# A change to a kernel

A Trainium2 kernel in raw Bass. Each change is traced through the code before it is run; then its result is given, and at the end why.

## The inputs

From the reference program:

~~~python
D_MODEL = 1024
BATCH = 1
SEQ = 1024
DEPTH = 1
HEAD_DIM = 64
CONV_WIDTH = D_MODEL // 2
CONV_K = 3
N_Q_HEADS = (D_MODEL // 2) // HEAD_DIM
N_KV_HEADS = 2
Q_PER_KV = N_Q_HEADS // N_KV_HEADS
ATTN_WIDTH = N_Q_HEADS * HEAD_DIM
KV_WIDTH = N_KV_HEADS * HEAD_DIM
MIX_WIDTH = CONV_WIDTH + ATTN_WIDTH
IN_WIDTH = 3 * CONV_WIDTH + ATTN_WIDTH + 2 * KV_WIDTH
WINDOW = 128
BLOCK = 128
N_BUCKETS = 32
MAX_DISTANCE = 128
N_EXPERTS = 32
TOP_K = 4
D_FF = D_MODEL
SWIGLU_LIMIT = 7.0
SWIGLU_ALPHA = 1.702
MOE_BLOCK = 128
EPS = 1e-5
kernel_name = "hymba_conv_swa_sink_t5_moe_block"
_drawn_inputs = setup_inputs
def setup_inputs(seed: int = 0) -> dict:
    key = jax.random.key(seed)
    ks = jax.random.split(key, 20)
    f32 = jnp.float32
    nrm = lambda k, shape, s: jax.random.normal(k, shape, f32) * s
    return {
        "x": nrm(ks[0], (BATCH, SEQ, D_MODEL), 1.0),
        "norm_mix": 1.0 + nrm(ks[1], (DEPTH, D_MODEL), 0.02),
        "w_in": nrm(ks[2], (DEPTH, D_MODEL, IN_WIDTH), D_MODEL ** -0.5),
        "b_in": nrm(ks[3], (DEPTH, IN_WIDTH), 0.02),
        "conv_w": nrm(ks[4], (DEPTH, CONV_K, CONV_WIDTH), CONV_K ** -0.5),
        "q_norm": 1.0 + nrm(ks[5], (DEPTH, HEAD_DIM), 0.02),
        "k_norm": 1.0 + nrm(ks[6], (DEPTH, HEAD_DIM), 0.02),
        "sinks": nrm(ks[7], (DEPTH, N_Q_HEADS), 1.0),
        "rel_bias": nrm(ks[8], (N_BUCKETS, N_Q_HEADS), 0.1),
        "out_norm_conv": 1.0 + nrm(ks[9], (DEPTH, CONV_WIDTH), 0.02),
        "out_norm_attn": 1.0 + nrm(ks[10], (DEPTH, ATTN_WIDTH), 0.02),
        "w_out": nrm(ks[11], (DEPTH, MIX_WIDTH, D_MODEL), MIX_WIDTH ** -0.5),
        "b_out": nrm(ks[12], (DEPTH, D_MODEL), 0.02),
        "norm_ffn": 1.0 + nrm(ks[13], (DEPTH, D_MODEL), 0.02),
        "w_router": nrm(ks[14], (DEPTH, D_MODEL, N_EXPERTS), D_MODEL ** -0.5),
        "b_router": nrm(ks[15], (DEPTH, N_EXPERTS), 0.01),
        "w1": nrm(ks[16], (DEPTH, N_EXPERTS, D_MODEL, 2 * D_FF), D_MODEL ** -0.5),
        "b1": nrm(ks[17], (DEPTH, N_EXPERTS, 2 * D_FF), 0.02),
        "w2": nrm(ks[18], (DEPTH, N_EXPERTS, D_FF, D_MODEL), D_FF ** -0.5),
        "b2": nrm(ks[19], (DEPTH, N_EXPERTS, D_MODEL), 0.02),
    }
def setup_inputs(seed=0):
    import zlib
    import numpy as np
    out = dict(_drawn_inputs(seed))
    spreads = {}
    factors = {'sinks': 5.325, 'b1': 6.852, 'b2': 7.921}
    for name, (base, spread) in spreads.items():
        noise = np.random.default_rng([zlib.crc32(name.encode()), seed]).standard_normal(out[name].shape)
        drawn = base * np.exp(spread * noise) if base else spread * noise
        out[name] = __import__('jax').numpy.asarray(drawn.astype(out[name].dtype))
    for name, factor in factors.items():
        out[name] = (out[name] * factor).astype(out[name].dtype)
    return out
~~~

## The kernel

This version passes the check below. Parts that the changes do not touch are left out, as marked.

~~~python
from contextlib import ExitStack
import numpy as np
import concourse.bass as bass
from concourse import mybir
ALU = mybir.AluOpType
ACT = mybir.ActivationFunctionType
F32 = mybir.dt.float32
BF16 = mybir.dt.bfloat16
I32 = mybir.dt.int32
U32 = mybir.dt.uint32
AX_X = mybir.AxisListType.X
P = 128
D = 1024
S = 1024
NB = S // P
KD = D // P
CW = 512
CC = CW // P
HD = 64
NH = 8
HALF = NH // 2
NKV = 2
AW = NH * HD
KVW = NKV * HD
# ... lines 25 to 28 left out
NE = 32
# ... lines 30 to 40 left out
PW = 256
# ... lines 42 to 46 left out
C_ID, C_TRI, C_IOTA, C_ONES, C_E, C_PART, C_TOK, C_HOT = 0, 128, 256, 512, 640, 672, 673, 721
# ... lines 48 to 74 left out
    def __init__(self, sem, unit=1, credit=0):
        self.sem, self.unit, self.credit = sem, unit, credit
# ... lines 77 to 79 left out
class Steps:
    def __init__(self, sem, per):
        self.sem, self.per, self.n = sem, per, 0
    def did(self, ins):
        ins.then_inc(self.sem, 1)
        self.n += 1
    def value(self, t):
        return t * self.per + self.n
# ... lines 88 to 91 left out
def head_of(s):
    return HALF * (s // HALF) + 2 * (s % 2) + s % HALF // 2
def mixer(nc, x_rows, out_rows, h2_rows, rel_rows, norm_mix, w_in, b_in, conv_w, q_norm, k_norm, sinks,
          rel_bias, out_norm_conv, out_norm_attn, w_out, b_out, norm_ffn, w_router, b_router, const,
          cst, tri_b, ones_b, picked, gates, before):
    ident = cst[:, C_ID:C_ID + P]
    with ExitStack() as ctx:
        def sb(name, shape, dt=F32):
            return ctx.enter_context(nc.sbuf_tensor(name, shape, dt))
        def ps(name, shape):
            return ctx.enter_context(nc.psum_tensor(name, shape, F32))
        all_sems = []
        def sem(name):
            all_sems.append(ctx.enter_context(nc.semaphore(name)))
            return all_sems[-1]
        credited = []
        def event(name, unit=1, credit=0):
            e = Event(sem(name), unit, credit)
            if credit:
                credited.append(e)
            return e
        w_in_sb = sb("w_in_sb", [P, KD, IN_W])
        w_out_sb = sb("w_out_sb", [P, KD, D])
        w_router_sb = sb("w_router_sb", [P, KD, NE])
        norm_ffn_row = sb("norm_ffn_row", [P, D])
# ... lines 117 to 121 left out
        attn_g_col = vectors[:, 36:40]
        q_norm_col = vectors[:, 40:41]
        k_norm_col = vectors[:, 41:42]
        b_qkv_row = sb("b_qkv_row", [P, AW + 2 * KVW])
        b_out_row = sb("b_out_row", [P, D])
        b_router_row = sb("b_router_row", [P, NE])
        q_scale_col = sb("q_scale_col", [P, 1])
        sink_row = sb("sink_row", [P, NH])
        rel_bias_sb = sb("rel_bias_sb", [NBUCKET, NH])
# ... lines 131 to 141 stand in the diff
        qk_sq = sb("qk_sq", [P, AW + KVW])
        qn = sb("qn", [P, AW])
        kn = sb("kn", [P, NKV, 2, HD])
        qT = sb("qT", [P, NH // 2, P])
        kT = sb("kT", [P, NKV, 2, P])
        v_keys = sb("v_keys", [P, 2, KVW])
        conv_u = sb("conv_u", [P, 2, P])
        conv_x = sb("conv_x", [P, CC, P + 2])
        conv_t = sb("conv_t", [P, 3, P])
        conv_y = sb("conv_y", [P, CC, P])
# ... lines 152 to 164 stand in the diff
        best_i = sb("best_i", [P, 8], U32)
        hot = sb("hot", [P, TOP_K, NE])
        hot_g = sb("hot_g", [P, TOP_K, NE])
        used = [0]
# ... lines 169 to 171 left out
        ss_x, ms_x, rstd_x = cols(1), cols(1), cols(1)
        ss_qk, ms_qk, rstd_qk = cols(NH + NKV), cols(NH + NKV), cols(NH + NKV)
        top, neg_top, sink_gap, sink_exp = cols(NH), cols(NH), cols(NH), cols(NH)
        row_sum, denom, rdenom = cols(NH), cols(NH), cols(NH)
        ss_ca, ms_ca, rstd_ca = cols(2), cols(2), cols(2)
        ss_f, ms_f, rstd_f = cols(1), cols(1), cols(1)
# ... lines 178 to 181 left out
        conv_ss = sb("conv_ss", [P, P])
        ps_q = ps("ps_q", [P, 512])
        ps_kv = ps("ps_kv", [P, 512])
        ps_c = ps("ps_c", [P, 2, 512])
        ps_s = ps("ps_s", [P, 2048])
# ... lines 187 to 192 stand in the diff
        qkv_w_loaded = [sem(f"qkv_w_loaded{i}") for i in range(2)]
        conv_w_loaded = [sem(f"conv_w_loaded{c}") for c in range(CC)]
        out_w_loaded = sem("out_w_loaded")
        cleared = sem("buffers_cleared")
# ... lines 197 to 207 left out
        x_squared = event("x_squared")
# ... lines 209 to 216 left out
        v_ready = event("v_ready")
# ... lines 218 to 222 left out
        conv_done = [event(f"conv_done{c}") for c in range(CC)]
        u_ready = [event(f"u_ready{c}") for c in range(CC)]
        conv_out = [event(f"conv_out{c}", 1, 1) for c in range(CC)]
        conv_squared = event("conv_squared")
        conv_scaled = event("conv_scaled")
        conv_summed = event("conv_summed")
        qk_turned = event("qk_turned")
        k_shifted = event("k_shifted")
        qT_ready = event("qT_ready")
        scored = [event(f"scored_{i}") for i in ("first", "second")]
# ... lines 233 to 246 stand in the diff
        res_loaded = event("res_loaded", 16)
        res_biased = event("res_biased")
        conv_mixed = event("conv_mixed")
        attn_mixed = event("attn_mixed")
        x1_ready = event("x1_ready", 1, 1)
        x1_squared = event("x1_squared")
# ... lines 253 to 258 left out
        parts_read = event("parts_read")
        conv_joined = event("conv_joined")
        routed = event("routed")
        logits_read = event("logits_read", 1, 1)
# ... lines 263 to 269 stand in the diff
        ctx.callback(clear_sems, nc, all_sems)
        block = ctx.enter_context(nc.Block())
        early = [
            (rel_const, const[:, C_HOT:C_W]),
            (rel_bias_sb[:], rel_bias),
            (sink_row[:], sinks[0].partition_broadcast(P)),
            (cst[:], const[:, 0:C_HOT]),
            (vector_rows[0:8, :], norm_mix.rearrange("o (k p) -> (o k) p", p=P)),
# ... lines 278 to 284 stand in the diff
            (vector_rows[41:42, HD:P], k_norm),
        ]
        late = [
# ... lines 288 to 293 left out
        def wait(eng, e, t):
            eng.wait_ge(e.sem, e.of(t))
        @block.sync
        def _(sp):
            w_rows = w_in[0].rearrange("(k p) n -> p k n", p=P)
            sp.dma_start(x_in[:], x_rows[0:P, :]).then_inc(x_loaded.sem, 16)
            for dst, src in early:
                sp.dma_start(dst, src).then_inc(early_loaded, 16)
            for i in range(2):
                part = slice(i * KD // 2, (i + 1) * KD // 2)
                sp.dma_start(w_in_sb[:, part, QKV0:IN_W], w_rows[:, part, QKV0:IN_W]).then_inc(qkv_w_loaded[i], 16)
            sp.dma_start(b_qkv_row[:], b_in[0, QKV0:IN_W].partition_broadcast(P)).then_inc(qkv_b_loaded, 16)
            sp.wait_ge(rel_made, 1)
            sp.dma_start(rel_rows, rel_row).then_inc(rel_stored, 16)
            def load_conv_w(c):
                for j in range(3):
                    first = j * CW + c * P
                    sp.dma_start(w_in_sb[:, :, first:first + P], w_rows[:, :, first:first + P]).then_inc(conv_w_loaded[c], 16)
            load_conv_w(0)
            sp.wait_ge(rel_stored, 16)
            slanted = bass.AP(tensor=rel_rows.tensor, offset=0, ap=[[1, P], [REL_W, NH], [1, 2 * P]])
            sp.dma_start(probs[:], slanted).then_inc(bias_loaded, 16)
            for c in range(1, CC):
# ... lines 317 to 323 stand in the diff
            def load_residual(t):
                wait(sp, x1_ready, t - 1)
                sp.dma_start(x_res[:], x_rows[bass.ds(t * P, P), :]).then_inc(res_loaded.sem, 16)
            with sp.Fori(0, NB - 1) as t:
# ... lines 328 to 331 left out
        def _(pool):
# ... lines 333 to 336 left out
            nc.gpsimd.memset(v_keys[:], 0.0).then_inc(cleared, 1)
# ... lines 338 to 341 left out
            def rsqrt(mean, t, src, dst, done):
                wait(pool, mean, t)
                nc.gpsimd.tensor_tensor(dst, src, minus_half[:, 0:src.shape[1]], ALU.pow).then_inc(done.sem, 1)
# ... lines 345 to 348 left out
            def add_taps_pool(t, c):
# ... lines 350 to 354 left out
                pool.wait_ge(pstep.sem, pstep.value(t))
                pstep.did(nc.gpsimd.tensor_tensor(conv_t[:, 1, :], conv_t[:, 2, :], conv_t[:, 1, :], ALU.add))
                pool.wait_ge(pstep.sem, pstep.value(t))
                nc.gpsimd.tensor_tensor(conv_t[:, 2, :], conv_t[:, 1, :], conv_t[:, 0, :], ALU.add).then_inc(tapped[c].sem, 1)
            def one_block(t, more, first=False):
# ... lines 360 to 362 left out
                if first:
                    wait(pool, biased[1], t)
                    nc.gpsimd.tensor_tensor(bias_all[:, :, 0:P], bias_prev[:],
                                            cst[:, C_ONES:C_ONES + P].unsqueeze(1).broadcast_to([P, NH, P]),
                                            ALU.mult).then_inc(bias_switched, 1)
                add_taps_pool(t, 3)
                for i in range(CC):
                    wait(pool, conv_out[i], t)
                wait(pool, conv_mixed, t - 1)
                nc.gpsimd.tensor_tensor(conv_s[:], conv_y[:], conv_g_col.unsqueeze(2).broadcast_to([P, CC, P]),
# ... lines 373 to 384 left out
                one_block(t, True)
            one_block(NB - 1, False)
        @block.scalar
# ... lines 388 to 394 stand in the diff
                wait(act, qk_ready, n)
                nc.scalar.activation(qk_sq[:], qk[:], ACT.Square).then_inc(qk_squared.sem, 1)
            def add_u_bias(t, c):
                wait(act, conv_done[c], t)
                if c < 2:
                    wait(act, conv_out[c + 2], t - 1)
                else:
# ... lines 402 to 407 stand in the diff
            square_qk(0)
            act.wait_ge(scale_made, 1)
# ... lines 410 to 416 stand in the diff
                nc.scalar.activation(kT[:, :, 1, :], ps_s[:, 512:512 + 2 * P].rearrange("p (v k) -> p v k", v=2),
# ... lines 418 to 439 stand in the diff
                for i in range(2):
                    wait(act, h2_turned[i], t)
                    nc.scalar.copy(h2T[:, 4 * i:4 * i + 4, :], ps_s[:, 512 * i:512 * i + 512].rearrange(
                        "p (k q) -> p k q", k=4)).then_inc(h2T_ready[i].sem, 1)
                wait(act, parts_routed, t)
                nc.scalar.copy(route_parts[:], ps_parts).then_inc(parts_read.sem, 1)
# ... lines 446 to 448 left out
                nc.scalar.activation(exp4, best[:, 0:TOP_K], ACT.Exp, bias=neg_best,
                                     accum_out=sum4).then_inc(best_exped.sem, 1)
# ... lines 451 to 455 left out
        def _(dve):
            def mean(ss, ms, width):
                return nc.vector.tensor_scalar(ms, ss, 1.0 / width, EPS, ALU.mult, ALU.add)
            def x_to_mean(n):
                wait(dve, x_squared, n)
                mean(ss_x, ms_x, D).then_inc(x_mean.sem, 1)
            def read_hT(n, i):
                wait(dve, x_turned[i], n)
                nc.vector.tensor_tensor(hT[:, 4 * i:4 * i + 4, :],
                                        ps_c[:, i, :].rearrange("p (k q) -> p k q", k=4),
                                        norm_mix_col[:, 4 * i:4 * i + 4].unsqueeze(2).broadcast_to([P, 4, P]),
                                        ALU.mult).then_inc(hT_ready[i].sem, 1)
            def read_qkv(n):
# ... lines 469 to 473 left out
                nc.vector.tensor_copy(v_keys[:, 0, :], v_keys[:, 1, :]).then_inc(v_shifted.sem, 1)
                wait(dve, v_shifted, n)
                nc.vector.tensor_tensor(v_keys[:, 1, :], ps_kv[:, KVW:2 * KVW], b_qkv_row[:, AW + KVW:],
                                        ALU.add).then_inc(v_ready.sem, 1)
            def norm_qk(n):
# ... lines 479 to 482 left out
                mean(ss_qk, ms_qk, HD).then_inc(qk_mean.sem, 1)
# ... lines 484 to 492 left out
            def gate_input(t, c):
                wait(dve, conv_done[c], t)
                wait(dve, u_ready[c], t)
                nc.vector.scalar_tensor_tensor(out=conv_x[:, c, 2:], in0=ps_c[:, c % 2, P:2 * P],
                                               scalar=b_in_col[:, CC + c:CC + c + 1], in1=conv_u[:, c % 2, :],
                                               op0=ALU.add, op1=ALU.mult).then_inc(gated[c].sem, 1)
            def add_taps(t, c):
                wait(dve, gated[c], t)
                then_wait(t, nc.vector.tensor_scalar(conv_t[:, 0, :], conv_x[:, c, 2:], conv_w_col[:, 2, c:c + 1],
                                                     None, ALU.mult))
                then_wait(t, nc.vector.scalar_tensor_tensor(
                    out=conv_t[:, 1, :], in0=conv_x[:, c, 1:P + 1], scalar=conv_w_col[:, 1, c:c + 1],
                    in1=conv_t[:, 0, :], op0=ALU.mult, op1=ALU.add))
                nc.vector.scalar_tensor_tensor(
                    out=conv_t[:, 2, :], in0=conv_x[:, c, 0:P], scalar=conv_w_col[:, 0, c:c + 1],
                    in1=conv_t[:, 1, :], op0=ALU.mult, op1=ALU.add).then_inc(tapped[c].sem, 1)
            def gate_output(t, c):
                wait(dve, tapped[c], t)
                nc.vector.scalar_tensor_tensor(out=conv_y[:, c, :], in0=ps_c[:, c % 2, 0:P], scalar=b_in_col[:, c:c + 1],
                                               in1=conv_t[:, 2, :], op0=ALU.add, op1=ALU.mult).then_inc(conv_out[c].sem, 1)
            def then_wait(t, ins):
                vstep.did(ins)
                dve.wait_ge(vstep.sem, vstep.value(t))
            def add_bias(t, i):
                part = slice(i * HALF, (i + 1) * HALF)
                nc.vector.tensor_tensor(probs[:, part, :], ps_heads[:, part, :], bias_all[:, part, :],
                                        ALU.add).then_inc(biased[i].sem, 1)
            def find_top(t, i):
                part = slice(i * HALF, (i + 1) * HALF)
                then_wait(t, nc.vector.tensor_tensor(top[:, part], denom[:, part], sink_slots[:, part], ALU.max))
# ... lines 523 to 528 stand in the diff
            nc.vector.tensor_copy(sink_slots[:].rearrange("p (g b a) -> p g b a", g=2, b=2),
                                  sink_row[:].rearrange("p (g a b) -> p g b a", g=2, b=2)).then_inc(slots_made, 1)
            nc.vector.tensor_copy(rel_bias_slots[:].rearrange("p (g b a) -> p g b a", g=2, b=2),
                                  rel_bias_sb[:].rearrange("p (g a b) -> p g b a", g=2, b=2)).then_inc(slots_made, 1)
            dve.wait_ge(rel_summed, 1)
            nc.vector.tensor_tensor(rel_row, ps_s[0:NH, 0:REL_W], rel_const[0:NH, REL_W:2 * REL_W],
                                    ALU.add).then_inc(rel_made, 1)
            dve.wait_ge(vectors_turned, 1)
            nc.vector.tensor_copy(vectors[:], ps_s[:, 512:554]).then_inc(vectors_ready, 1)
# ... lines 538 to 544 left out
            nc.vector.tensor_copy(bias_prev[:], ps_heads[:, :, 0:P]).then_inc(bias_flipped, 1)
            nc.vector.tensor_copy(bias_all[:, :, P:2 * P], ps_heads[:, :, P:2 * P]).then_inc(bias_flipped, 1)
            dve.wait_ge(bias_flipped, 2)
            nc.vector.tensor_copy(tri_b[:], cst[:, C_TRI:C_TRI + P])
            nc.vector.tensor_copy(ones_b[:], cst[:, C_ONES:C_ONES + P])
# ... lines 550 to 605 stand in the diff
                wait(dve, conv_mixed, t)
# ... lines 607 to 612 stand in the diff
                wait(dve, attn_mixed, t)
                nc.vector.scalar_tensor_tensor(out=x1[:], in0=ps_s[:, D:2 * D], scalar=rstd_ca[:, 1:2],
                                               in1=x1[:], op0=ALU.mult, op1=ALU.add).then_inc(x1_ready.sem, 1)
                if more:
                    read_hT(t + 1, 1)
                wait(dve, x1_squared, t)
                mean(ss_f, ms_f, D).then_inc(f_mean.sem, 1)
                wait(dve, f_rstd, t)
                nc.vector.scalar_tensor_tensor(out=h2[:], in0=x1[:], scalar=rstd_f, in1=norm_ffn_row[:],
# ... lines 622 to 633 left out
                then_wait(t, nc.vector.tensor_tensor(
                    hot[:], cst[:, C_E:C_E + NE].unsqueeze(1).broadcast_to([P, TOP_K, NE]),
                    best_f[:, 0:TOP_K].unsqueeze(2).broadcast_to([P, TOP_K, NE]), ALU.is_equal))
                then_wait(t, nc.vector.tensor_reduce(picked[:, bass.ds(t, 1), :].rearrange("p o e -> p (o e)"),
                                                     hot[:].rearrange("p k e -> p e k"), AX_X, ALU.max))
# ... lines 639 to 642 left out
                then_wait(t, nc.vector.reciprocal(rsum4, sum4))
                then_wait(t, nc.vector.tensor_scalar(gate4, exp4, rsum4, None, ALU.mult))
                then_wait(t, nc.vector.tensor_tensor(hot_g[:], hot[:], gate4.unsqueeze(2).broadcast_to([P, TOP_K, NE]),
# ... lines 646 to 654 left out
        def _(pe):
# ... lines 656 to 659 left out
            def project_q(n):
                for k in range(KD):
# ... lines 662 to 664 left out
                    pe.matmul(ps_q[:], hT[:, k, :], w_in_sb[:, k, QKV0:QKV0 + AW], start=(k == 0), stop=(k == KD - 1))
            def project_kv(n, ks=range(KD)):
                for k in ks:
                    last = pe.matmul(ps_kv[:, 0:2 * KVW], hT[:, k, :], w_in_sb[:, k, QKV0 + AW:IN_W],
# ... lines 669 to 671 left out
            def route_quarters(t):
                for r in range(2):
                    wait(pe, h2T_ready[r], t)
                    for g in range(4):
                        k = 4 * r + g
                        last = pe.matmul(ps_parts[g * NE:(g + 1) * NE, :], w_router_sb[:, k, :], h2T[:, k, :],
                                         start=(r == 0), stop=(r == 1), tile_position=(0, g * NE))
                last.then_inc(parts_routed.sem, 1)
            def project_conv(t, c, parts=range(3)):
                pe.wait_ge(conv_w_loaded[c], 48)
                for j in parts:
                    for k in range(KD):
                        first = j * CW + c * P
                        last = pe.matmul(ps_c[:, c % 2, j * P:(j + 1) * P], w_in_sb[:, k, first:first + P],
# ... lines 686 to 706 stand in the diff
                      start=True, stop=True).then_inc(rel_summed, 1)
            pe.transpose(ps_s[:, 512:554], vector_rows, ident[0:42, 0:42]).then_inc(vectors_turned, 1)
            wait(pe, x_normed, 0)
# ... lines 710 to 715 left out
            for i in range(4):
                last = pe.matmul(ps_s[:, i * 512:(i + 1) * 512], rel_const[:, 2 * REL_W:], probs[:, 2 * i:2 * i + 2, :].rearrange(
                    "p h k -> p (h k)"), start=True, stop=True)
# ... lines 719 to 725 stand in the diff
                    pe.transpose(ps_s[:, i * P:(i + 1) * P], qn[:, i * P:(i + 1) * P], ident)
                for i in range(NKV):
# ... lines 728 to 735 stand in the diff
                    h = head_of(s)
                    a = HD * (h % 2)
                    last = pe.matmul(ps_heads[:, s, :], qT[a:a + HD, h // 2, :],
                                     kT[a:a + HD, h // (NH // NKV), :, :].rearrange("p j k -> p (j k)"),
# ... lines 740 to 781 stand in the diff
                    project_q(t + 1)
                wait(pe, h2_ready, t)
                for i in range(2):
                    for k in range(4 * i, 4 * i + 4):
                        last = pe.transpose(ps_s[:, k * P:(k + 1) * P], h2[:, k * P:(k + 1) * P], ident)
# ... lines 787 to 794 left out
                last = pe.matmul(ps_route, route_parts[:], cst[:, C_STACK:C_STACK + NE], start=True, stop=True)
# ... lines 796 to 799 left out
def experts(nc, h2_rows, out_rows, w1, b1, w2, b2, cst, tri_b, ones_b, picked, gates, before):
    ident = cst[:, C_ID:C_ID + P]
    ones = cst[:, C_ONES:C_ONES + P]
# ... lines 803 to 806 left out
    with ExitStack() as ctx:
        def sb(name, shape, dt=F32):
            return ctx.enter_context(nc.sbuf_tensor(name, shape, dt))
        def ps(name, shape):
            return ctx.enter_context(nc.psum_tensor(name, shape, F32))
        def sem(name):
            return ctx.enter_context(nc.semaphore(name))
        credited = []
        def event(name, unit=1, credit=0):
            e = Event(sem(name), unit, credit)
            if credit:
                credited.append(e)
            return e
        def wait(eng, e, t):
            eng.wait_ge(e.sem, e.of(t))
# ... lines 822 to 867 left out
        earlier = sb("earlier", [P, P])
        order = sb("order", [P, P], BF16)
        ends = sb("ends", [1, len(SIZES)], I32)
        ended, started, first, held, size, past = (sb(n, [P, 1]) for n in ("ended", "started", "first", "held", "size", "past"))
# ... lines 872 to 889 left out
        rstep = Steps(sem("routing_step"), 0)
# ... lines 891 to 955 left out
        def _(sp):
            def load_pieces(i, e):
                w, first = (w1, 2 * i * PW) if 2 * i < P1 else (w2, (2 * i - P1) * PW)
                src = w[0, e, :, first:first + 2 * PW].rearrange("o (k p) f -> p (o k) f", p=P)
                sp.dma_start(w_slot[:, i, :, :], src).then_inc(w_loaded[i].sem, 16)
            sp.wait_ge(pool_moved.sem, 32)
            sp.wait_ge(rows_moved.sem, 16)
            wide, narrow_jobs = job_counts(sp)
            with sp.If(wide > 0):
                with sp.Fori(0, wide) as q:
                    e = expert_of(sp, q)
                    for i in range(LOADS):
                        wait(sp, w_used[i], q - 1)
                        load_pieces(i, bass.ds(e, 1))
            with sp.If(narrow_jobs > 0):
                with sp.Fori(0, narrow_jobs) as t:
                    q = t + wide
                    e = expert_of(sp, q)
                    for i in range(LOADS):
                        wait(sp, w_used[i], q - 1)
                        load_pieces(i, bass.ds(e, 1))
                        if i == W1_LOADS - 1:
                            wait(sp, hid_read[W1_LOADS - 1], t - 1)
                            src = b1[0, bass.ds(e, 1), :].rearrange("o f -> (o f)")
                            sp.dma_start(b1_row[:], src.partition_broadcast(P)).then_inc(b1_loaded.sem, 16)
                    wait(sp, out_read[1], t - 1)
                    src = b2[0, bass.ds(e, 1), :].rearrange("o f -> (o f)")
                    sp.dma_start(b2_row[:], src.partition_broadcast(P)).then_inc(b2_loaded.sem, 16)
        @block.gpsimd
        def _(pool):
            pool.dma_start(y_rows[0:NE, 0, :], b1[0, :, 0:D]).then_inc(pool_moved.sem, 16)
            pool.dma_start(y_rows[0:NE, 1, :], b1[0, :, D:2 * D]).then_inc(rows_moved.sem, 16)
# ... lines 988 to 1006 left out
            def get(done, i, n):
                nc.gpsimd.indirect_dma_start(
                    out=x_got[0:n, i, :], out_offset=None, in_=h2_rows,
                    in_offset=bass.IndirectOffsetOnAxis(ap=idx_next[0:n, i:i + 1], axis=0)).then_inc(done.sem, 16)
# ... lines 1011 to 1052 left out
        def _(act):
            nc.scalar.copy(iota_b[:], cst[:, C_IOTA:C_IOTA + CAP]).then_inc(counters_copied, 1)
            nc.scalar.copy(entry[:, :, 0], cst[:, C_TOK:C_TOK + NB]).then_inc(counters_copied, 1)
            nc.scalar.copy(entry[:, :, 1], cst[:, C_TOK + NB:C_TOK + 2 * NB]).then_inc(counters_copied, 1)
            for bank in ps_flat:
                nc.scalar.activation(bank, cst[:, 0:2 * CAP], ACT.Copy, scale=0.0).then_inc(units_cleared, 1)
            act.wait_ge(biases_read, 3)
            def wide_job(q):
                e = expert_of(act, q)
                wait(act, unit_read[PIECES - 1], q - 1)
                nc.scalar.copy(b2_cur[:], b2T[:, :, bass.ds(e, 1)].rearrange("p m o -> p (m o)")).then_inc(b2_ready.sem, 1)
# ... lines 1064 to 1068 left out
                for p in range(P1, PIECES):
                    wait(act, unit_done[p], q)
                    for u in range(2):
                        m = 2 * (p - P1) + u
                        last = nc.scalar.activation(yT[:, m, :], ps_unit[p % RING][:, u, :], ACT.Identity,
                                                    bias=b2_cur[:, m:m + 1])
# ... lines 1075 to 1092 left out
        def _(dve):
            v = nc.vector
            def then_wait(ins):
                rstep.did(ins)
                dve.wait_ge(rstep.sem, rstep.n)
# ... lines 1098 to 1105 left out
            def read_list(t):
# ... lines 1107 to 1112 left out
                v.tensor_reduce(gate_next[:], list_sb[:, :, 2:5], AX_X, ALU.add).then_inc(gate_summed.sem, 1)
            then_wait(v.scalar_tensor_tensor(out=token[:], in0=cst[:, C_TOK:C_TOK + NB], scalar=32.0,
# ... lines 1115 to 1123 left out
            then_wait(v.tensor_scalar(limits[:, 0, :], cst[:, C_IOTA:C_IOTA + last_size], float(SIZE_STEP), float(SIZES[0]),
                                      ALU.mult, ALU.add))
            then_wait(v.tensor_scalar(marks[:], cst[:, C_IOTA:C_IOTA + len(SIZES)], float(P),
# ... lines 1127 to 1140 left out
            then_wait(v.tensor_scalar(first[:], started[:], job, -float(CAP), ALU.subtract, ALU.mult))
            then_wait(v.scalar_tensor_tensor(out=junk_e[:, 2, :], in0=cst[:, C_E:C_E + NE], scalar=ended[:], in1=counts[:],
                                             op0=ALU.is_equal, op1=ALU.mult, accum_out=held[:]))
            then_wait(v.tensor_scalar(past[:], ended[:], NE - 0.5, 4096.0, ALU.is_gt, ALU.mult))
            then_wait(v.scalar_tensor_tensor(out=limits[:, 1, :], in0=limits[:, 0, :], scalar=first[:],
                                             in1=held[:].broadcast_to([P, last_size]), op0=ALU.add, op1=ALU.is_lt,
                                             accum_out=size[:]))
# ... lines 1148 to 1153 left out
            v.tensor_copy(fields[:, 2:3], first[:]).then_inc(fields_cast, 1)
            then_wait(v.tensor_tensor(other[:], counts[:].unsqueeze(1).broadcast_to([P, NB, NE]), rank[:], ALU.subtract))
            then_wait(v.tensor_tensor(other[:], other[:], token[:].unsqueeze(2).broadcast_to([P, NB, NE]), ALU.add))
# ... lines 1157 to 1162 left out
            v.tensor_scalar(order[:], cst[:, C_IOTA:C_IOTA + P], order_rank[:], None, ALU.is_equal).then_inc(order_ready, 1)
# ... lines 1164 to 1203 left out
            turned = ps_flat[0].rearrange("p (j u e) -> p j u e", u=2, e=NE)
            b1_units = b1T[:].rearrange("p (j u) e -> p j u e", u=2)
            v.tensor_copy(b1_units[:, :, 0, :], turned[:, :, 0, :]).then_inc(biases_read, 1)
            v.tensor_scalar(b1_units[:, :, 1, :], turned[:, :, 1, :], 1.0, None, ALU.add).then_inc(biases_read, 1)
# ... lines 1208 to 1244 left out
            def read_narrow_list(t):
# ... lines 1246 to 1250 left out
                v.tensor_reduce(gate_next[:, 0:1], list_sb[:, 0, 2:5], AX_X, ALU.add).then_inc(gate_summed.sem, 1)
# ... lines 1252 to 1313 left out
        def _(pe):
# ... lines 1315 to 1330 left out
            def piece(q, p, n):
# ... lines 1332 to 1335 left out
                first = p % 2 * PW
# ... lines 1337 to 1401 left out
            def biases():
                pe.wait_ge(pool_moved.sem, 32)
                pe.wait_ge(rows_moved.sem, 16)
                for m in range(2 * P1):
                    first = (m // 2) * PW + m % 2
# ... lines 1407 to 1443 left out
def program(nc, x, norm_mix, w_in, b_in, conv_w, q_norm, k_norm, sinks, rel_bias, out_norm_conv,
# ... lines 1445 to 1449 left out
    with ExitStack() as ctx:
        cst = ctx.enter_context(nc.sbuf_tensor("cst", [P, C_HOT], F32))
# ... lines 1452 to 1455 left out
        before = ctx.enter_context(nc.sbuf_tensor("before", [P, NB + 1, NE], BF16))
# ... lines 1457 to 1480 left out
~~~

## The check

Each version is built for the chip and then run in the instruction-level simulator with its race detector on. The run must end, and the outputs must be finite and agree with the reference within bounds. A version can fail by a data race, a semaphore race, a deadlock, NaN or inf, wrong values, a read of memory that it has not written, or a refusal by the build. The simulator fills memory that was never written with NaN and refuses most reads of bytes that still belong to an earlier tile.

## Change 1, to the kernel above

~~~diff
--- before.py
+++ after.py
@@ -131,11 +131,9 @@
         rel_bias_slots = sb("rel_bias_slots", [NBUCKET, NH])
         sink_slots = sb("sink_slots", [P, NH])
         minus_half = sb("minus_half", [P, NH + NKV])
-        bias_prev = sb("bias_prev", [P, NH, P])
         bias_all = sb("bias_all", [P, NH, 2 * P])
         x_in = sb("x_in", [P, D])
         x_res = sb("x_res", [P, D])
-        junk = sb("junk", [P, D])
         xn = sb("xn", [P, D])
         hT = sb("hT", [P, KD, P])
         qk = sb("qk", [P, AW + KVW])
@@ -152,13 +150,16 @@
         conv_sq = sb("conv_sq", [P, CC, P])
         conv_s = sb("conv_s", [P, CC, P])
         probs = sb("probs", [P, NH, 2 * P])
-        pT = sb("pT", [P, 2, 2 * P])
-        attn = sb("attn", [P, AW])
+        pT = sb("pT", [P, 2, 2, HALF * P])
+        diag = sb("diag", [P, NH, P])
+        attn_ss = sb("attn_ss", [P, P])
         attnT = sb("attnT", [P, CC, P])
         x1 = sb("x1", [P, D])
         h2 = sb("h2", [P, D])
         h2T = sb("h2T", [P, KD, P])
         small = sb("small", [P, 160])
+        bias_prev = h2[:].rearrange("p (h q) -> p h q", h=NH)
+        attn_sq = qk_sq[:, 0:AW].rearrange("p (c q) -> p c q", c=CC)
         rel_const = x1[:, 0:2 * REL_W + P]
         vector_rows = h2[0:42, 0:P]
         rel_row = h2T[:].rearrange("p k q -> p (k q)")[0:NH, 0:REL_W]
@@ -187,6 +188,7 @@
         ps_heads = ps_s[:].rearrange("p (h k) -> p h k", h=NH)
         ps_route = ps_s[:, 1024:1024 + NE]
         ps_parts = ps_s[:, 1536:1536 + P]
+        ps_turned = [[ps_q[:], ps_kv[:]], [ps_s[:, 1024:1536], ps_s[:, 1536:2048]]]
         early_loaded = sem("early_loaded")
         late_loaded = sem("late_loaded")
         qkv_b_loaded = sem("qkv_b_loaded")
@@ -233,14 +235,14 @@
         biased = [event(f"biased_{i}") for i in ("first", "second")]
         bias_switched = sem("bias_switched")
         neg_ready = [event(f"neg_ready_{i}") for i in ("first", "second")]
-        exped = [event(f"exped{h}") for h in range(NH)]
-        sink_exped = event("sink_exped")
-        p_turned = [event(f"p_turned{h}") for h in range(NH)]
-        pT_ready = [event(f"pT_ready{h}") for h in range(NH)]
-        av_done = [event(f"av_done{h}", 1, 1) for h in range(NH)]
-        attn_ready = event("attn_ready")
+        exped = [event(f"exped_{i}") for i in ("first", "second")]
+        diag_ready = [event(f"diag_ready_{i}") for i in ("first", "second")]
+        p_turned = [[event(f"p_turned_{i}{j}") for j in range(2)] for i in ("first", "second")]
+        pT_ready = [[event(f"pT_ready_{i}{j}") for j in range(2)] for i in ("first", "second")]
+        av_done = event("av_done")
         attn_squared = event("attn_squared")
-        attn_turned = event("attn_turned")
+        attn_joined = event("attn_joined")
+        attn_summed = event("attn_summed")
         attnT_ready = event("attnT_ready")
         ca_mean = event("conv_attn_mean")
         ca_rstd = event("conv_attn_rstd")
@@ -263,7 +265,7 @@
         stored = event("rows_stored", 32, 1)
         best_ready = event("best_ready")
         best_exped = event("best_exped")
-        vstep = Steps(sem("vector_step"), 21)
+        vstep = Steps(sem("vector_step"), 23)
         pstep = Steps(sem("pool_step"), 8)
         gated = [event(f"gated{c}") for c in range(CC)]
         tapped = [event(f"tapped{c}") for c in range(CC)]
@@ -278,7 +280,8 @@
             (vector_rows[8:20, :], b_in[:, 0:QKV0].rearrange("o (k p) -> (o k) p", p=P)),
             (vector_rows[20:32, :], conv_w.rearrange("o j (c p) -> (o j c) p", p=P)),
             (vector_rows[32:36, :], out_norm_conv.rearrange("o (k p) -> (o k) p", p=P)),
-            (vector_rows[36:40, :], out_norm_attn.rearrange("o (k p) -> (o k) p", p=P)),
+            (vector_rows[36:40, 0:HD], out_norm_attn[:, 0:AW // 2].rearrange("o (h d) -> (o h) d", d=HD)),
+            (vector_rows[36:40, HD:P], out_norm_attn[:, AW // 2:AW].rearrange("o (h d) -> (o h) d", d=HD)),
             (vector_rows[40:41, 0:HD], q_norm),
             (vector_rows[40:41, HD:P], q_norm),
             (vector_rows[41:42, 0:HD], k_norm),
@@ -317,7 +320,11 @@
                 load_conv_w(c)
             for dst, src in late:
                 sp.dma_start(dst, src).then_inc(late_loaded, 16)
-            sp.dma_start(w_out_sb[:], w_out[0].rearrange("(k p) n -> p k n", p=P)).then_inc(out_w_loaded, 16)
+            sp.dma_start(w_out_sb[:, 0:CC, :], w_out[0, 0:CW, :].rearrange("(k p) n -> p k n", p=P)).then_inc(out_w_loaded, 16)
+            for i in range(2):
+                first = CW + i * AW // 2
+                sp.dma_start(w_out_sb[i * HD:(i + 1) * HD, CC:, :],
+                             w_out[0, first:first + AW // 2, :].rearrange("(h d) n -> d h n", d=HD)).then_inc(out_w_loaded, 16)
             def load_block(n, rows):
                 wait(sp, x_normed, n)
                 sp.dma_start(x_in[:], rows).then_inc(x_loaded.sem, 16)
@@ -388,7 +395,7 @@
         def _(act):
             def prepare(n):
                 wait(act, x_loaded, n)
-                nc.scalar.activation(junk[:], x_in[:], ACT.Square, accum_out=ss_x).then_inc(x_squared.sem, 1)
+                nc.scalar.activation(xn[:], x_in[:], ACT.Square, accum_out=ss_x).then_inc(x_squared.sem, 1)
                 wait(act, x_rstd, n)
                 nc.scalar.activation(xn[:], x_in[:], ACT.Copy, scale=rstd_x).then_inc(x_normed.sem, 1)
             def square_qk(n):
@@ -402,6 +409,17 @@
                     wait(act, conv_out[c - 2], t)
                 nc.scalar.activation(conv_u[:, c % 2, :], ps_c[:, c % 2, 2 * P:3 * P], ACT.Identity,
                                      bias=b_in_col[:, 2 * CC + c:2 * CC + c + 1]).then_inc(u_ready[c].sem, 1)
+            def exp_half(t, i):
+                wait(act, neg_ready[i], t)
+                for h in range(HALF):
+                    s = HALF * i + h
+                    nc.scalar.activation(probs[:, s, :], probs[:, s, :], ACT.Exp, bias=neg_top[:, s:s + 1],
+                                         accum_out=row_sum[:, s:s + 1])
+                part = slice(i * HALF, (i + 1) * HALF)
+                nc.scalar.activation(sink_exp[:, part], sink_gap[:, part], ACT.Exp).then_inc(exped[i].sem, 1)
+            def turn_read_act(t, i):
+                wait(act, p_turned[i][1], t)
+                nc.scalar.copy(pT[:, i, 1, :], ps_turned[i][1]).then_inc(pT_ready[i][1].sem, 1)
             prepare(0)
             act.wait_ge(vectors_ready, 1)
             nc.scalar.activation(q_scale_col[:], q_norm_col, ACT.Copy, scale=HD ** -0.5).then_inc(scale_made, 1)
@@ -410,7 +428,6 @@
             act.wait_ge(cleared, 6)
             def one_block(t, more):
                 add_u_bias(t, 0)
-                add_u_bias(t, 1)
                 wait(act, qk_turned, t)
                 nc.scalar.copy(kT[:, :, 0, :], kT[:, :, 1, :]).then_inc(k_shifted.sem, 1)
                 wait(act, k_shifted, t)
@@ -418,22 +435,22 @@
                                      ACT.Copy, scale=k_norm_col)
                 nc.scalar.activation(qT[:].rearrange("p h q -> p (h q)"), ps_s[:, 0:512],
                                      ACT.Copy, scale=q_scale_col[:]).then_inc(qT_ready.sem, 1)
+                add_u_bias(t, 1)
+                exp_half(t, 0)
                 add_u_bias(t, 2)
-                for s in range(NH):
-                    if s % HALF == 0:
-                        wait(act, neg_ready[s // HALF], t)
-                    nc.scalar.activation(probs[:, s, :], probs[:, s, :], ACT.Exp, bias=neg_top[:, s:s + 1],
-                                         accum_out=row_sum[:, s:s + 1]).then_inc(exped[s].sem, 1)
+                exp_half(t, 1)
                 add_u_bias(t, 3)
-                nc.scalar.activation(sink_exp, sink_gap, ACT.Exp).then_inc(sink_exped.sem, 1)
+                turn_read_act(t, 0)
+                turn_read_act(t, 1)
                 wait(act, conv_out[3], t)
                 nc.scalar.activation(conv_sq[:], conv_y[:], ACT.Square).then_inc(conv_squared.sem, 1)
                 if more:
                     prepare(t + 1)
-                wait(act, attn_ready, t)
-                nc.scalar.activation(junk[:, 0:AW], attn[:], ACT.Square, accum_out=ss_ca[:, 1:2]).then_inc(attn_squared.sem, 1)
+                wait(act, attnT_ready, t)
+                nc.scalar.activation(qk_sq[:, 0:AW], ps_c[:, 0, :],
+                                     ACT.Square).then_inc(attn_squared.sem, 1)
                 wait(act, x1_ready, t)
-                nc.scalar.activation(junk[:], x1[:], ACT.Square, accum_out=ss_f).then_inc(x1_squared.sem, 1)
+                nc.scalar.activation(h2[:], x1[:], ACT.Square, accum_out=ss_f).then_inc(x1_squared.sem, 1)
                 act.dma_start(out_rows[bass.ds(t * P, P), :], x1[:]).then_inc(stored.sem, 16)
                 wait(act, h2_ready, t)
                 act.dma_start(h2_rows[bass.ds(t * P, P), :], h2[:]).then_inc(stored.sem, 16)
@@ -523,6 +540,17 @@
                 nc.vector.tensor_tensor(sink_gap[:, part], sink_slots[:, part], top[:, part], ALU.subtract)
                 nc.vector.tensor_scalar(neg_top[:, part], top[:, part], -1.0, None,
                                         ALU.mult).then_inc(neg_ready[i].sem, 1)
+            def normalise(t, i):
+                part = slice(i * HALF, (i + 1) * HALF)
+                wait(dve, exped[i], t)
+                then_wait(t, nc.vector.tensor_tensor(denom[:, part], row_sum[:, part], sink_exp[:, part], ALU.add))
+                then_wait(t, nc.vector.reciprocal(rdenom[:, part], denom[:, part]))
+                nc.vector.tensor_tensor(diag[:, part, :], ident.unsqueeze(1).broadcast_to([P, HALF, P]),
+                                        rdenom[:, part].unsqueeze(2).broadcast_to([P, HALF, P]),
+                                        ALU.mult).then_inc(diag_ready[i].sem, 1)
+            def read_turned(t, i, j):
+                wait(dve, p_turned[i][j], t)
+                nc.vector.tensor_copy(pT[:, i, j, :], ps_turned[i][j]).then_inc(pT_ready[i][j].sem, 1)
             dve.wait_ge(cleared, 6)
             x_to_mean(0)
             dve.wait_ge(early_loaded, all_early)
@@ -550,56 +578,48 @@
             def one_block(t, more, first=False):
                 vstep.n = 0
                 then_wait(t, nc.vector.tensor_copy(conv_x[:, :, 0:2], conv_x[:, :, P:P + 2]))
-                for c in range(2):
-                    gate_input(t, c)
-                    add_taps(t, c)
-                    gate_output(t, c)
-                gate_input(t, 2)
+                gate_input(t, 0)
+                add_taps(t, 0)
+                gate_output(t, 0)
+                gate_input(t, 1)
                 wait(dve, scored[0], t)
                 if not first:
                     dve.wait_ge(bias_switched, 1)
-                wait(dve, av_done[NH - 1], t - 1)
                 add_bias(t, 0)
                 wait(dve, biased[0], t)
                 then_wait(t, nc.vector.tensor_reduce(denom[:, 0:HALF], probs[:, 0:HALF, :], AX_X, ALU.max))
                 wait(dve, scored[1], t)
                 add_bias(t, 1)
                 find_top(t, 0)
+                add_taps(t, 1)
+                gate_output(t, 1)
                 wait(dve, biased[1], t)
                 then_wait(t, nc.vector.tensor_reduce(denom[:, HALF:NH], probs[:, HALF:NH, :], AX_X, ALU.max))
                 find_top(t, 1)
+                normalise(t, 0)
+                gate_input(t, 2)
+                normalise(t, 1)
                 gate_output(t, 2)
-                for s in range(NH):
-                    wait(dve, p_turned[s], t)
-                    if s >= 2:
-                        wait(dve, av_done[s - 2], t)
-                    nc.vector.tensor_copy(pT[:, s % 2, :], (ps_q, ps_kv)[s % 2][:, 0:2 * P]).then_inc(pT_ready[s].sem, 1)
-                    if s == 2:
-                        gate_input(t, 3)
-                    elif s == 6:
-                        gate_output(t, 3)
-                wait(dve, sink_exped, t)
-                then_wait(t, nc.vector.tensor_tensor(denom, row_sum, sink_exp, ALU.add))
-                then_wait(t, nc.vector.reciprocal(rdenom.rearrange("p (g a b) -> p g b a", g=2, b=2),
-                                                   denom.rearrange("p (g b a) -> p g b a", g=2, b=2)))
+                gate_input(t, 3)
+                read_turned(t, 0, 0)
+                read_turned(t, 1, 0)
+                gate_output(t, 3)
                 if more:
                     x_to_mean(t + 1)
                 wait(dve, conv_squared, t)
                 nc.vector.tensor_reduce(conv_ss[:], conv_sq[:].rearrange("p c q -> p q c"), AX_X,
                                         ALU.add).then_inc(conv_joined.sem, 1)
-                wait(dve, av_done[NH - 1], t)
-                nc.vector.tensor_tensor(attn[:].rearrange("p (h d) -> p h d", d=HD),
-                                        ps_c[:, 0, :].rearrange("p (h d) -> p h d", d=HD),
-                                        rdenom.unsqueeze(2).broadcast_to([P, NH, HD]), ALU.mult).then_inc(attn_ready.sem, 1)
+                wait(dve, av_done, t)
+                nc.vector.tensor_tensor(attnT[:].rearrange("p (a b) q -> p a b q", b=2),
+                                        ps_c[:, 0, :].rearrange("p (a b q) -> p a b q", b=2, q=P),
+                                        attn_g_col.rearrange("p (b a) -> p a b", a=2).unsqueeze(3).broadcast_to([P, 2, 2, P]),
+                                        ALU.mult).then_inc(attnT_ready.sem, 1)
+                wait(dve, attn_squared, t)
+                nc.vector.tensor_reduce(attn_ss[:], attn_sq.rearrange("p c q -> p q c"), AX_X,
+                                        ALU.add).then_inc(attn_joined.sem, 1)
+                wait(dve, attn_summed, t)
                 wait(dve, conv_summed, t)
-                nc.vector.tensor_copy(ss_ca[:, 0:1], ps_kv[:, 2 * P:2 * P + 1]).then_inc(vstep.sem, 1)
-                vstep.n += 1
-                wait(dve, attn_turned, t)
-                nc.vector.tensor_tensor(attnT[:], ps_c[:, 1, :].rearrange("p (c q) -> p c q", c=CC),
-                                        attn_g_col.unsqueeze(2).broadcast_to([P, CC, P]),
-                                        ALU.mult).then_inc(attnT_ready.sem, 1)
-                dve.wait_ge(vstep.sem, vstep.value(t))
-                wait(dve, attn_squared, t)
+                then_wait(t, nc.vector.tensor_copy(ss_ca, ps_kv[:, 2 * P:2 * P + 2]))
                 mean(ss_ca, ms_ca, CW).then_inc(ca_mean.sem, 1)
                 if more:
                     read_hT(t + 1, 0)
@@ -607,6 +627,8 @@
                 wait(dve, ca_rstd, t)
                 wait(dve, res_biased, t)
                 wait(dve, stored, t - 1)
+                if first:
+                    dve.wait_ge(bias_switched, 1)
                 dve.wait_ge(late_loaded, all_late)
                 then_wait(t, nc.vector.scalar_tensor_tensor(out=x1[:], in0=ps_s[:, 0:D], scalar=rstd_ca[:, 0:1],
                                                             in1=x_res[:], op0=ALU.mult, op1=ALU.add))
@@ -686,21 +708,28 @@
                                          hT[:, k, :], start=(k == 0), stop=(k == KD - 1))
                 if parts[-1] == 2:
                     last.then_inc(conv_done[c].sem, 1)
-            def turn_p(t, s):
-                wait(pe, exped[s], t)
-                if s >= 2:
-                    wait(pe, pT_ready[s - 2], t)
+            def turn_p(t, i):
+                wait(pe, diag_ready[i], t)
                 for j in range(2):
-                    last = pe.transpose((ps_q, ps_kv)[s % 2][:, j * P:(j + 1) * P], probs[:, s, j * P:(j + 1) * P], ident)
-                last.then_inc(p_turned[s].sem, 1)
-            def attend(t, s):
-                h = head_of(s)
-                kv = h // (NH // NKV)
-                wait(pe, pT_ready[s], t)
+                    for h in range(HALF):
+                        s = HALF * i + h
+                        last = pe.matmul(ps_turned[i][j][:, h * P:(h + 1) * P], probs[:, s, j * P:(j + 1) * P], diag[:, s, :],
+                                         start=True, stop=True)
+                    last.then_inc(p_turned[i][j].sem, 1)
+            def attend(t):
+                wait(pe, v_ready, t)
+                wait(pe, conv_out[2], t)
                 for j in range(2):
-                    last = pe.matmul(ps_c[:, 0, h * HD:(h + 1) * HD], pT[:, s % 2, j * P:(j + 1) * P],
-                                     v_keys[:, j, kv * HD:(kv + 1) * HD], start=(j == 0), stop=(j == 1))
-                last.then_inc(av_done[s].sem, 1)
+                    for i in range(2):
+                        wait(pe, pT_ready[i][j], t)
+                    for i in range(2):
+                        last = pe.matmul(ps_c[i * HD:(i + 1) * HD, 0, :], v_keys[:, j, i * HD:(i + 1) * HD], pT[:, i, j, :],
+                                         start=(j == 0), stop=(j == 1), tile_position=(0, i * HD))
+                last.then_inc(av_done.sem, 1)
+            def sum_squares(t, joined, ss, i, done):
+                wait(pe, joined, t)
+                pe.matmul(ps_kv[:, 2 * P + i:2 * P + i + 1], ss[:], cst[:, C_ONES:C_ONES + 1],
+                          start=True, stop=True).then_inc(done.sem, 1)
             pe.wait_ge(early_loaded, all_early)
             pe.wait_ge(slots_made, 2)
             pe.matmul(ps_s[0:NH, 0:REL_W], rel_bias_slots[:], rel_const[0:NBUCKET, 0:REL_W],
@@ -719,7 +748,7 @@
             last.then_inc(bias_turned, 1)
             def one_block(t, more):
                 project_conv(t, 0)
-                project_conv(t, 1)
+                project_conv(t, 1, (0,))
                 wait(pe, qk_normed, t)
                 pe.wait_ge(bias_flipped, 2)
                 for i in range(NH // 2):
@@ -728,8 +757,7 @@
                     last = pe.transpose(ps_s[:, 512 + i * P:512 + (i + 1) * P],
                                         kn[:, i, :, :].rearrange("p j d -> p (j d)"), ident)
                 last.then_inc(qk_turned.sem, 1)
-                wait(pe, conv_out[0], t)
-                project_conv(t, 2)
+                project_conv(t, 1, (1, 2))
                 wait(pe, qT_ready, t)
                 wait(pe, logits_read, t - 1)
                 for s in (0, 2, 1, 3, 4, 6, 5, 7):
@@ -740,42 +768,33 @@
                                      start=True, stop=True)
                     if s % HALF == HALF - 1:
                         last.then_inc(scored[s // HALF].sem, 1)
+                wait(pe, conv_out[0], t)
+                project_conv(t, 2)
                 wait(pe, conv_out[1], t)
-                project_conv(t, 3, (0, 1))
-                turn_p(t, 0)
-                project_conv(t, 3, (2,))
-                for s in range(NH):
-                    if s + 1 < NH:
-                        turn_p(t, s + 1)
-                    if s == 0:
-                        wait(pe, conv_out[2], t)
-                        wait(pe, v_ready, t)
-                    attend(t, s)
+                project_conv(t, 3)
+                for i in range(2):
+                    turn_p(t, i)
+                attend(t)
                 wait(pe, conv_scaled, t)
                 wait(pe, biased[1], t)
-                pe.wait_ge(out_w_loaded, 16)
+                pe.wait_ge(out_w_loaded, 48)
                 for n in range(2):
                     for k in range(CC):
                         last = pe.matmul(ps_s[:, n * 512:(n + 1) * 512], conv_s[:, k, :],
                                          w_out_sb[:, k, n * 512:(n + 1) * 512], start=(k == 0), stop=(k == CC - 1))
                     if n == 0:
-                        wait(pe, conv_joined, t)
-                        pe.matmul(ps_kv[:, 2 * P:2 * P + 1], conv_ss[:], cst[:, C_ONES:C_ONES + 1],
-                                  start=True, stop=True).then_inc(conv_summed.sem, 1)
-                        wait(pe, attn_ready, t)
-                        wait(pe, conv_out[3], t)
-                        for c in range(CC):
-                            turned = pe.transpose(ps_c[:, 1, c * P:(c + 1) * P], attn[:, c * P:(c + 1) * P], ident)
-                        turned.then_inc(attn_turned.sem, 1)
+                        sum_squares(t, conv_joined, conv_ss, 0, conv_summed)
                 last.then_inc(conv_mixed.sem, 1)
+                sum_squares(t, attn_joined, attn_ss, 1, attn_summed)
+                wait(pe, attnT_ready, t)
                 if more:
                     wait(pe, x_normed, t + 1)
+                    wait(pe, conv_out[3], t)
                     turn_x(t + 1, 0)
-                wait(pe, attnT_ready, t)
                 for n in range(2):
                     for k in range(CC):
                         last = pe.matmul(ps_s[:, D + n * 512:D + (n + 1) * 512], attnT[:, k, :],
-                                         w_out_sb[:, CC + k, n * 512:(n + 1) * 512], start=(k == 0), stop=(k == CC - 1))
+                                         w_out_sb[:, CC + head_of(k), n * 512:(n + 1) * 512], start=(k == 0), stop=(k == CC - 1))
                 last.then_inc(attn_mixed.sem, 1)
                 if more:
                     turn_x(t + 1, 1)
~~~

### Trace

1. Hunks in order.
- SBUF: drops `bias_prev`, `junk`, `attn`; `pT` becomes [P,2,2,512]; adds `diag`, `attn_ss`; `bias_prev` aliases `h2`, `attn_sq` aliases `qk_sq[:, 0:512]`.
- `ps_turned`: `ps_q`, `ps_kv`, and banks 2, 3 of `ps_s`.
- Events become per half; `vstep` 21 to 23.
- `out_norm_attn` load split into two `early` DMAs; `w_out` into three DMAs, PE waits 48.
- ACT: Square outputs go to `xn`, `h2`, `qk_sq`; new `exp_half`, `turn_read_act`; order changed.
- DVE: `normalise`, `read_turned`, reordered conv, `av_done[NH-1]` wait removed, new `attnT` and `attn_ss`, a `bias_switched` wait.
- PE: `turn_p` as matmuls with `diag`, `attend` column-tiled, `sum_squares`, `head_of(k)` in `w_out`.

2. SBUF growth per partition. Removed 4096+4096+2048 bytes; `pT` grows 2048 to 8192; `diag` 4096, `attn_ss` 512. Net +512 bytes. The total cannot be formed, since `IN_W` and several tiles are left out.

3. Does `vstep` count 23? Old diff section: conv_x copy 1, `add_taps` twice 4, reduces 2, `find_top` 2, denom and reciprocal 2, `ss_ca` 1, giving 12. New: 1+4+2+2, `normalise` 2×2, `ss_ca` 1, giving 14. 21+2 = 23, so block t ends at 23(t+1). `all_early` is defined in left-out lines; whether it follows the list length is not visible.

4. Layout. `head_of` over slots 0..7 gives 0,2,1,3,4,6,5,7. `attend` puts kv group i on partitions 64i..64i+63, column chunk k holding head 4i+head_of(k). `vector_rows[36+h]` holds gains of head h and head 4+h. Chunk k = 2a+b reads gain column 2b+a: k=1 takes 2, k=2 takes 1, equal to `head_of(k)`. `w_out_sb[i*64+d, CC+h]` holds row CW+256i+64h+d and is indexed `CC + head_of(k)`. Gains and weights both match. `rdenom` and `diag` are now in slot order on both sides, and `probs.T @ diag` scales each query column by its own reciprocal.

5. Deadlock in the new order, t=0. PE: conv 0, part 0 of conv 1, qk transposes, parts 1 and 2 of conv 1, scores after `qT_ready`, conv 2 after `conv_out[0]`, conv 3 after `conv_out[1]`, `turn_p`. ACT `add_u_bias(1)` follows `qT_ready` and needs `conv_done[1]`, raised before PE waits on `qT_ready`. `exp_half(0)` needs `find_top(0)`. `add_u_bias(2)` needs `conv_done[2]` and `conv_out[0]`; `normalise(0)` needs `exped[0]`, earlier on ACT; `gate_input(2)` needs `u_ready[2]`; `normalise(1)` needs `exped[1]`, next on ACT. `turn_p(1)` needs only `diag_ready[1]`. `sum_squares(attn)` needs `attn_joined`, from `attn_squared`, from `attnT_ready`, from `av_done`. No cycle appears; Pool's tap waits at lines 350 to 354 are left out.

6. `exped[i]` rides on the `sink_exp` activation, behind four Exp activations on the same queue that write `probs` and `row_sum`. The Trainium skill, PSUM — Partial Sum Buffer, states that the ScalarE queue is strict FIFO and that an increment attached to an engine instruction fires at its completion. `neg_ready` on `neg_top` covers `sink_gap` in the same way. `sink_exp[:, part]` and `sink_gap[:, part]` are written per half before use.

7. PSUM writes of `turn_p`. `ps_q` and `ps_kv` were read by `read_qkv(t)` on DVE before `normalise`, so `diag_ready[0]` covers them. Banks 2, 3 of `ps_s` held scores of slots 4..7, read by `add_bias(t, 1)`; DVE waits `biased[1]` before `normalise(1)`. Each [128,128] write is a closed group with `start=True`, which clears bits and leaves data. DVE reads `ps_q` and bank 2; ACT reads `ps_kv` and bank 3, all distinct banks.

8. `attend`. Output is bank 0 of `ps_c`, after `conv_out[2]`. The two groups sit on partitions 0..63 and 64..127, different quadrants, so the second `start=True` leaves the first group's bits alone. N = 512 fp32 is one bank. `tile_position=(0, 64)` equals the output's start partition. All four `pT_ready` are waited. The next block's `pT` writes follow `p_turned` of t+1, later on PE than `av_done`.

9. Later writes to the same banks. `sum_squares` writes `ps_kv` columns 256 and 257 after PE has waited on `pT_ready[0][1]`, ACT's read of that bank. DVE copies both columns after `attn_summed` and `conv_summed`. The attention mix into banks 2, 3 follows `pT_ready[1][0]` and `pT_ready[1][1]`.

10. Bank 0 of `ps_c` after `av_done`. DVE reads it for `attnT`; ACT reads it only after `attnT_ready`, so the two reads are serial. Which bank does `turn_x(t+1, 0)` write? `read_hT` reads `ps_c[:, i, :]`, so bank 0. PE has just waited `attn_joined`, which follows `attn_squared`, and `attnT_ready`; both readers are finished. Bank 1 is covered by the new `wait(pe, conv_out[3], t)`.

11. `xn` as Square output in `prepare(t+1)`. Its earlier readers are `turn_x(t, 0)` and `turn_x(t, 1)` on PE, issued in block t−1; ACT has since waited `qk_turned(t)`, later on PE. The Copy rewrites `xn` after `x_rstd`, which descends from `x_squared`. Ordered both ways.

12. `h2` as Square output after `x1_ready(t)`. Earlier readers: the `h2_rows` store of t−1, covered by `wait(dve, stored, t - 1)` ahead of `x1_ready`; PE transposes of t−1, covered by ACT's `h2_turned` waits. The DVE write of `h2` follows `x1_squared`. At t=0 Pool reads `bias_prev` there; `dve.wait_ge(bias_switched, 1)` precedes `x1_ready(0)`. The copy into `bias_prev` overwrites `vector_rows`; DVE has already waited `vectors_turned`, PE's read of those rows.

13. `qk_sq` as `attn_sq`. Its earlier reader is `norm_qk(t)` on DVE, before `attnT_ready(t)`. The next writer `square_qk(t+1)` waits `qk_ready`, raised in `read_qkv` (lines left out); `read_qkv(t+1)` needs `read_hT(t+1, ·)`, which DVE issues after the `attn_ss` reduce and its waits on `attn_summed`.

14. The removed `av_done[NH-1]` wait guarded `probs` against PE reads of t−1. `add_bias` still waits `scored[0](t)`, later on PE than `turn_p(t−1)`; the Trainium skill, TensorE: Matmul & The Clock Gate, states that matmuls complete in program order. DVE also waited `av_done(t−1)` in its previous block, which protects `diag` too. `denom` is reused for the maximum, and `find_top`'s `then_wait` completes its read before `normalise` overwrites it. `attn_ss` is rewritten only after DVE waited `attn_summed` of t−1.

15. Events for t=0, 3, 7. Each new event is raised once per block with unit 1 and no credit, and none is waited at t−1, so waits see 1, 4, 8. The last block skips `prepare` and `turn_x` only.

16. Weighing. No certain fault is found. The riskiest access is PE's `turn_x(t+1, 0)` into bank 0 of `ps_c` after ACT's Square read, closed by `sum_squares(t, attn_joined, ...)`; next is the `h2` alias at t=0, closed by the new `bias_switched` wait. Open points are the SBUF margin, `all_early` and Pool's left-out waits. The forecast is a pass.

Verdict before the run: it passes the check (chance of passing: 77 in 100).

### Result

The version passed the check. It also gave the right result on a Trainium2 chip.

## Why change 1 passed

A near version failed with a data race:

~~~text
PsumBankConflict: PSUM bank conflict (core 0): Activation READ(ps_c) and the earlier DVE READ(ps_c) both use PSUM bank 2, partitions 0-31, and nothing orders them: the earlier instruction is DVE instruction #56 and engine Activation is only synchronized with DVE instructions through #54.
Prior Instruction I-512 : DVE TensorTensor wait:S[av_done]>=1 out=[dt.float32@attnT_set:[[512, 128], [1, 512]]] in=[dt.float32@ps_c_set:[[1024, 128], [1, 512]], dt.float32@vectors_set+36:[[42, 128], [1, 2], [2, 2], [0, 128]]] op=AluOpType.mult  update:S[attnT_ready]++1
[cut]
~~~

From that version to this one:

~~~diff
--- before.py
+++ after.py
@@ -447,5 +447,5 @@
                 if more:
                     prepare(t + 1)
-                wait(act, av_done, t)
+                wait(act, attnT_ready, t)
                 nc.scalar.activation(qk_sq[:, 0:AW], ps_c[:, 0, :],
                                      ACT.Square).then_inc(attn_squared.sem, 1)
~~~

The tightest place is the first bank of `ps_c` after `av_done`, which the change makes two engines read. DVE reads `ps_c[:, 0, :]` to build `attnT`, and ACT squares the same bank into `qk_sq[:, 0:AW]`. Before the change ACT squared `attn[:]` in SBUF, so the pair did not exist.

The deciding rule comes from the Trainium skill, PSUM — Partial Sum Buffer: two engines on one bank and quadrant at once collide, even when both only read. The message applies the same rule.

`wait(act, attnT_ready, t)` keeps it right. `attnT_ready` is raised by the DVE read itself, so ACT starts only after that read completes.

The near version had `wait(act, av_done, t)`. That orders ACT after PE's write but not after DVE, since both readers are released by one increment. The message names the DVE side, I-512, which waits on `av_done`, reads `ps_c`, writes `attnT` and updates `attnT_ready`. Its bank 2 is likely `ps_c[:, 0, :]`, after `ps_q` and `ps_kv`. The Activation read is likely the Square, the only instruction between the changed wait and ACT's next wait. The near version on a chip: not run.

The next writer there, likely `turn_x(t + 1, 0)`, follows PE's waits on `attn_joined` and `attnT_ready`.

The trace in hindsight. Step 10 decided it: it found both readers of the bank and closed them with `attnT_ready`. Step 16 ranked `turn_x` as riskiest rather than this pair. Step 10 is also wrong to call `wait(pe, conv_out[3], t)` new: the change moves it from before the removed `attn` transposes.

Step 15 is false in "skips `prepare` and `turn_x` only": `if more:` also guards `x_to_mean(t + 1)`, both `read_hT(t + 1, ·)` calls and PE's waits on `x_normed` and `conv_out[3]`.

Left-out lines carried step 7 (the `ps_q` read), step 10 (the bank of `turn_x`), step 13 (`read_qkv`, `norm_qk`) and step 15 (`e.of`).

The result settles the SBUF margin, `all_early` and Pool's waits.

To carry over. When a change gives a PSUM bank a second reader on another engine, check that one reader waits on the other's completion. A shared wait on the producing matmul leaves the two reads free to collide.
